# A change to a kernel

A Trainium2 kernel in raw Bass. Each change is traced through the code before it is run; then its result is given, and at the end why.

## The inputs

From the reference program:

~~~python
D_MODEL = 1024
BATCH = 1
SEQ = 1024
DEPTH = 1
HEAD_DIM = 64
ATTN_HEADS = 8
ATTN_KV_HEADS = 2
ATTN_GROUP = ATTN_HEADS // ATTN_KV_HEADS
WINDOW = 128
ATTN_WIDTH = ATTN_HEADS * HEAD_DIM
ATTN_KV_WIDTH = ATTN_KV_HEADS * HEAD_DIM
RET_HEADS = 4
RET_HEAD_DIM = 128
RET_WIDTH = RET_HEADS * RET_HEAD_DIM
RET_CHUNK = 128
PEER_HEADS = 8
PEER_N_KEYS = 128
PEER_N_EXPERTS = PEER_N_KEYS * PEER_N_KEYS
PEER_QUERY_DIM = 256
PEER_HALF_DIM = PEER_QUERY_DIM // 2
PEER_TOPK = 16
PEER_BLOCK = 128
DEEPNORM_ALPHA = (2 * DEPTH) ** 0.25
DEEPNORM_BETA = (8 * DEPTH) ** -0.25
LN_EPS = 1e-5
GN_EPS = 1e-5
IN_SPLITS = (ATTN_WIDTH, ATTN_KV_WIDTH, ATTN_KV_WIDTH, RET_WIDTH, RET_WIDTH, RET_WIDTH, RET_WIDTH, D_MODEL, D_MODEL)
IN_WIDTH = sum(IN_SPLITS)
V_COLUMN_GROUPS = (2, 5)
kernel_name = "hybrid_swa_retention_peer_deepnorm"
_drawn_inputs = setup_inputs
def setup_inputs(seed: int = 0) -> dict:
    key = jax.random.key(seed)
    ks = jax.random.split(key, 16)
    f32 = jnp.float32
    def normal(k, shape, scale):
        return jax.random.normal(k, shape, f32) * scale
    col_scale = np.concatenate([np.full((w,), DEEPNORM_BETA if i in V_COLUMN_GROUPS else 1.0, np.float32)
                                for i, w in enumerate(IN_SPLITS)])
    return {
        "x": normal(ks[0], (BATCH, SEQ, D_MODEL), 1.0),
        "w_in": normal(ks[1], (DEPTH, D_MODEL, IN_WIDTH), D_MODEL ** -0.5) * jnp.asarray(col_scale),
        "attn_sinks": normal(ks[2], (DEPTH, ATTN_HEADS), 0.5),
        "ret_gn_gain": 1.0 + normal(ks[3], (DEPTH, RET_WIDTH), 0.02),
        "w_attn_branch": normal(ks[4], (DEPTH, ATTN_WIDTH, D_MODEL), DEEPNORM_BETA * ATTN_WIDTH ** -0.5),
        "w_ret_branch": normal(ks[5], (DEPTH, RET_WIDTH, D_MODEL), DEEPNORM_BETA * RET_WIDTH ** -0.5),
        "w_out": normal(ks[6], (DEPTH, D_MODEL, D_MODEL), DEEPNORM_BETA * D_MODEL ** -0.5),
        "ln_mix_gain": 1.0 + normal(ks[7], (DEPTH, D_MODEL), 0.02),
        "ln_mix_bias": normal(ks[8], (DEPTH, D_MODEL), 0.02),
        "w_peer_query": normal(ks[9], (DEPTH, D_MODEL, PEER_HEADS * PEER_QUERY_DIM), D_MODEL ** -0.5),
        "peer_sub_keys": normal(ks[10], (DEPTH, 2, PEER_N_KEYS, PEER_HALF_DIM), PEER_HALF_DIM ** -0.5),
        "peer_down": normal(ks[11], (DEPTH, PEER_N_EXPERTS, D_MODEL), D_MODEL ** -0.5),
        "peer_up": normal(ks[12], (DEPTH, PEER_N_EXPERTS, D_MODEL), DEEPNORM_BETA),
        "ln_ffn_gain": 1.0 + normal(ks[13], (DEPTH, D_MODEL), 0.02),
        "ln_ffn_bias": normal(ks[14], (DEPTH, D_MODEL), 0.02),
    }
def setup_inputs(seed=0):
    import zlib
    import numpy as np
    out = dict(_drawn_inputs(seed))
    spreads = {}
    factors = {'attn_sinks': 4.683, 'ret_gn_gain': 5.16, 'ln_ffn_gain': 2.741, 'ln_ffn_bias': 2.873}
    for name, (base, spread) in spreads.items():
        noise = np.random.default_rng([zlib.crc32(name.encode()), seed]).standard_normal(out[name].shape)
        drawn = base * np.exp(spread * noise) if base else spread * noise
        out[name] = __import__('jax').numpy.asarray(drawn.astype(out[name].dtype))
    for name, factor in factors.items():
        out[name] = (out[name] * factor).astype(out[name].dtype)
    return out
~~~

## The kernel

This version passes the check below. Parts that the changes do not touch are left out, as marked.

~~~python
from contextlib import ExitStack
import concourse.bass as bass
import numpy as np
from concourse import mybir
F32 = mybir.dt.float32
U32 = mybir.dt.uint32
ALU = mybir.AluOpType
ACT = mybir.ActivationFunctionType
AX = mybir.AxisListType.X
P = 128
D = 1024
KD = D // P
S = 1024
TILES = 2
NT = TILES * P
BLOCKS = S // NT
HD, KVH, GROUP = 64, 2, 4
AH = KVH * GROUP
RH = 4
PH, TOPK, NK = 8, 16, 128
SLOTS = PH * TOPK
ALPHA = float(2.0 ** 0.25)
EPS = 1e-5
FAR = 1.0e30
LOWEST = -3.0e38
RING = 8
PAIR = 2
GROUPS = TILES * SLOTS // PAIR
TGROUPS = SLOTS // PAIR
WRING = 3
BANKS = 6
PARTS = (
    [("kv",), ("qa", 0), ("qa", 1), ("scores", 0, 0), ("qr", 0), ("turn", 0, 0), ("scores", 0, 1),
     ("qr", 1), ("pv", 0, 0), ("turn", 0, 1), ("scores", 1, 0), ("kr", 0), ("pv", 0, 1), ("turn", 1, 0),
     ("scores", 1, 1), ("kr", 1), ("pv", 1, 0), ("turn", 1, 1), ("vr", 0), ("pv", 1, 1), ("vr", 1),
     ("gr", 0), ("ret_scores", 0), ("gr", 1), ("ret_out", 0), ("gate", 0), ("ret_turn", 0),
     ("ret_scores", 1), ("gate", 1), ("ret_out", 1), ("ret_turn", 1)]
    + [p for m in range(0, KD, 2)
       for p in ([("gate", m), ("gate", m + 1)] if m else []) + [("branch", m), ("branch", m + 1)]]
    + [("out", n) for n in range(4)] + [("norm", 0), ("x1turn", 0), ("norm", 1), ("x1turn", 1)]
    + [p for h in range(PH) for p in (("query", h), ("halves", h))]
    + [("pick", 0, s) for s in range(6)] + [("publish",)] + [("pick", 1, s) for s in range(6)]
)
PAIRS = [p for p in PARTS if p[0] in ("kv", "qa", "qr", "kr", "vr", "gr", "gate", "out", "query")
         or (p[0] == "branch" and p[1] % 2 == 0)]
PAIR_AT = {p: n for n, p in enumerate(PAIRS)}
for _m in range(1, KD, 2):
    PAIR_AT[("branch", _m)] = PAIR_AT[("branch", _m - 1)]
USES = []
for _p in PARTS:
    _n = {"scores": 2, "turn": 2, "ret_scores": 2, "ret_out": 2, "x1turn": 2, "norm": 0, "pick": 0, "publish": 0}
    USES += [(*_p, i) for i in range(_n.get(_p[0], 1))]
USE_AT = {u: n for n, u in enumerate(USES)}
LAST_USE = [USE_AT[(p[0], p[1] + 1, 0) if p[0] == "branch" else (*p, 0)] for p in PAIRS]
BANK_USES = [len(range(b, len(USES), BANKS)) for b in range(BANKS)]
BUF_PAIRS = [len(range(b, len(PAIRS), WRING)) for b in range(WRING)]
C_IDENT, C_DIST, C_RMASK, C_QDEC, C_KDEC, C_IOTA, C_END = np.cumsum([0, P, 2 * P, RH * P, RH * P, RH, TOPK]).tolist()
R_MG, R_MB, R_FG, R_FB, R_GN, R_SINK, R_END = np.cumsum([0, D, D, D, D, RH * P, AH]).tolist()
def log_gammas():
    return np.log1p(-(2.0 ** (-5.0 - np.arange(RH, dtype=np.float32)))).astype(np.float32)
def constants():
    c = np.zeros((P, C_END), np.float32)
# ... lines 63 to 74 left out
def build(nc, xT_d, xn_d, w_d, keys_d, const_d, par_d, rows_d, out_d):
    slopes = [float(2.0 ** (-8.0 * (h + 1) / AH)) for h in range(AH)]
    chunk_decay = [float(np.exp(np.float32(P) * g)) for g in log_gammas()]
    with ExitStack() as ctx:
        def sb(name, shape, dt=F32):
            return ctx.enter_context(nc.sbuf_tensor(name, shape, dt))
        def sem(name):
            return ctx.enter_context(nc.semaphore(name))
        ps = ctx.enter_context(nc.psum_tensor("ps", [P, 8, 512], F32))
# ... lines 84 to 92 left out
        keys = sb("keys", [P, 2, NK])
        weights = sb("weights", [P, WRING, 2, KD, P])
        rows = sb("rows", [P, RING, 2, D])
        xT = sb("xT", [P, KD, NT])
        x1n = sb("x1n", [P, TILES, D])
        qrT = x1n[:, 0, :].rearrange("p (h n) -> p h n", h=RH)
        krT = x1n[:, 1, :].rearrange("p (h n) -> p h n", h=RH)
        kT = sb("kT", [P, 3, P])
        v = sb("v", [P, 3, P])
        qT = sb("qT", [P, GROUP, NT])
        vr = sb("vr", [P, TILES, RH * P])
        swish = sb("swish", [P, TILES, RH * P])
        gates = sb("gates", [P, 2, 2, NT])
        pick8k = sb("pick8k", [P, 2, D])
        probs = pick8k[:, 0, :].rearrange("p (j s) -> p j s", j=GROUP)
        probsT = pick8k[:, 1, :].rearrange("p (k n) -> p k n", k=2)
        cand = pick8k[:, :, :].rearrange("p a b -> p (a b)").rearrange("p (h c) -> p h c", h=PH)
        attnT = sb("attnT", [P, GROUP, NT])
        retT = sb("retT", [P, RH, NT])
        maskedT = sb("maskedT", [P, RH * P])
        kd = sb("kd", [P, RH * P])
        qd = sb("qd", [P, RH, P])
        ret = sb("ret", [P, RH * P])
        state = sb("state", [P, RH * P])
        merged = sb("merged", [P, KD, NT])
        onehot = merged[:, :, :].rearrange("p a b -> p (a b)").rearrange("p (s a) -> p s a", a=TOPK)
        queryT = sb("queryT", [P, 2, NT])
        small = sb("small", [P, 32])
        stats = sb("stats", [P, RH, 6])
        mv = sb("mv", [P, RH, 2])
        rstd = sb("rstd", [P, RH])
        variance = sb("variance", [P, RH])
        roottmp = sb("roottmp", [P, RH])
        rest = sb("rest", [P, 2, TOPK * TOPK])
        val = maskedT[:, :].rearrange("p (t a h k) -> p t a h k", t=TILES, a=2, h=PH)
        idx = kd[:, :].bitcast(U32).rearrange("p (t a h k) -> p t a h k", t=TILES, a=2, h=PH)
        idxf, posf = (qd[:, 2 * i:2 * i + 2, :] for i in range(2))
        part_e = ret[:, 0:2 * SLOTS].rearrange("p (a s) -> p a s", a=2)
        posu = ret[:, 2 * SLOTS:].bitcast(U32).rearrange("p (a s) -> p a s", a=2)
        topv = sb("topv", [P, PH, TOPK])
        topp = sb("topp", [P, SLOTS], U32)
        gsum = sb("gsum", [P, 2, PH])
        expert_next = sb("expert_next", [P, TILES, SLOTS], U32)
        gate_next = sb("gate_next", [P, TILES, SLOTS])
        expert = sb("expert", [P, TILES, SLOTS], U32)
        gate = sb("gate", [P, TILES, SLOTS])
        x1 = sb("x1", [P, TILES, D])
        hdot = sb("hdot", [P, 2, PAIR])
        hact = sb("hact", [P, 2, PAIR])
        diag = sb("diag", [P, 2, PAIR, P])
        y = sb("y", [P, D])
        fstats = sb("fstats", [P, 2, 6])
# ... lines 145 to 157 left out
        published = sem("published")
        gathered = [sem(f"gathered{b}") for b in range(RING)]
        dots_done, gelu_done, diag_ready = sem("dots_done"), sem("gelu_done"), sem("diag_ready")
        up_done, acc_read = sem("up_done"), sem("acc_read")
# ... lines 162 to 164 left out
        def at(b, per, n):
            return b * per + n
        def started(b):
            return not isinstance(b, int) or b > 0
        def filled(b, *use):
            return at(b, len(USES), USE_AT[use] + 1)
        def bank_no(*use):
            return USE_AT[use] % BANKS
        def bank_of(*use):
            return ps[:, bank_no(*use), :]
        def free(b, *use):
            return at(b, BANK_USES[bank_no(*use)], USE_AT[use] // BANKS + 1)
        def stands(b, *uses):
            last = {bank_no(*u): u for u in sorted(uses, key=USE_AT.get)}
            return [(emptied[n], free(b, *u) + 1) for n, u in last.items()]
        def settle(eng):
            eng.sem_inc(passed[eng is pool_engine], 1)
        def spread(g, mix, done):
            goal = min(len(PARTS), (g + 1) * len(PARTS) // (GROUPS - 6) + 1)
            while done[0] < goal:
                next(mix)
                done[0] += 1
        block = ctx.enter_context(nc.Block())
        @block.sync
        def _(sp):
            sp.dma_start(const[:, :], const_d).then_inc(const_landed, 16)
            def loads(b):
                if started(b):
                    sp.wait_ge(bank_full, at(b, len(USES), 0))
                sp.dma_start(xT[:, :, :], xT_d[bass.ds(b, 1)].rearrange("b p k n -> (b p) k n")).then_inc(xT_landed, 16)
                for n, pair in enumerate(PAIRS):
                    if n >= WRING:
                        sp.wait_ge(bank_full, at(b, len(USES), LAST_USE[n - WRING] + 1))
                    elif started(b):
                        last = max(m for m in range(len(PAIRS)) if m % WRING == n)
                        sp.wait_ge(bank_full, at(b - 1, len(USES), LAST_USE[last] + 1))
                    sp.dma_start(weights[:, n % WRING].rearrange("p u k c -> p (u k c)"),
                                 w_d[n]).then_inc(landed[n % WRING], 16)
                    if isinstance(b, int) and n == 0:
                        sp.dma_start(par[:, :], par_d).then_inc(const_landed, 16)
                        sp.dma_start(keys[:, :, :], keys_d).then_inc(const_landed, 16)
                    if pair == ("gate", 5):
                        sp.wait_ge(bank_full, filled(b, "ret_turn", 1, 0))
                        sp.dma_start(x1n[:, :, :],
                                     xn_d[bass.ds(b, 1)].rearrange("b p t d -> (b p) t d")).then_inc(xn_landed, 16)
            loads(0)
            with sp.Fori(1, BLOCKS) as b:
                loads(b)
        @block.gpsimd
        def _(pool):
            def gathers(b):
                for g in range(GROUPS):
                    t, s0 = g // TGROUPS, (g % TGROUPS) * PAIR
                    if g % TGROUPS == 0:
                        pool.wait_ge(published, at(b, TILES, t + 1))
                    if started(b) or g >= RING // PAIR:
                        pool.wait_ge(up_done, at(b, GROUPS, g - RING // PAIR + 1))
                        settle(pool)
                    for i in range(PAIR):
                        buf = (g * PAIR + i) % RING
                        pool.indirect_dma_start(
                            out=rows[:, buf].rearrange("p a d -> p (a d)"), out_offset=None, in_=rows_d,
                            in_offset=bass.IndirectOffsetOnAxis(ap=expert[:, t, s0 + i:s0 + i + 1], axis=0),
                        ).then_inc(gathered[buf], 16)
            gathers(0)
            with pool.Fori(1, BLOCKS) as b:
                gathers(b)
        @block.scalar
        def _(act):
            def copy(out, use, b, scale=1.0, part=None):
                act.wait_ge(bank_full, filled(b, *use))
                bank = bank_of(*use)
                act.activation(out, bank if part is None else bank[part], ACT.Copy, scale=scale).then_inc(emptied[bank_no(*use)], 1)
            def mixer(b):
                for part in PARTS:
                    kind, *pos = part
                    if kind == "qa":
                        i = pos[0]
                        copy(qT[:, 2 * i:2 * i + 2, :].rearrange("p j n -> p (j n)"), (*part, 0), b, HD ** -0.5)
                    elif kind in ("qr", "kr"):
                        i = pos[0]
                        if part == ("qr", 0) and started(b):
                            act.wait_ge(published, at(b, TILES, 0))
                        to = qrT if kind == "qr" else krT
                        copy(to[:, 2 * i:2 * i + 2, :].rearrange("p j n -> p (j n)"), (*part, 0), b,
                             P ** -0.5 if kind == "qr" else 1.0)
                    elif kind == "scores":
                        c, h = pos
                        n = c * KVH + h
                        lo = P if isinstance(b, int) and b == 0 and c == 0 else 0
                        act.wait_ge(max_ready, at(b, 2 * KVH, n + 1))
                        for j in range(GROUP):
                            act.activation(probs[:, j, lo:], probs[:, j, lo:], ACT.Exp, bias=small[:, 4 + j:5 + j],
                                           accum_out=small[:, 12 + j:13 + j])
                        act.activation(small[:, 16:20], small[:, 8:12], ACT.Exp).then_inc(exp_done, 1)
                    elif kind == "turn":
                        c, h = pos
                        for k in range(2):
                            copy(probsT[:, k, :], (*part, k), b)
                    elif kind == "pv":
                        c, h = pos
                        half = slice(HD * h, HD * h + HD)
                        act.wait_ge(bank_full, filled(b, *part, 0))
                        bank = bank_of(*part, 0)
                        act.activation(attnT[half, :, c * P:c * P + P],
                                             bank[half].rearrange("p (j n) -> p j n", j=GROUP), ACT.Copy).then_inc(emptied[bank_no(*part, 0)], 1)
                    elif kind in ("gr", "gate"):
                        n = pos[0]
                        act.wait_ge(bank_full, filled(b, *part, 0))
                        bank = bank_of(*part, 0)
                        if kind == "gate":
                            for bank_emptied, turn in stands(b, ("branch", n - 2, 0) if n >= 2 else ("gr", n, 0)):
                                act.wait_ge(bank_emptied, turn)
                        elif started(b):
                            for bank_emptied, turn in stands(b - 1, ("branch", KD - 2 + n, 0)):
                                act.wait_ge(bank_emptied, turn)
                        ins = act.activation(gates[:, n % 2].rearrange("p a n -> p (a n)"), bank, ACT.Exp, scale=-1.0)
                        if kind == "gate":
# ... lines 283 to 285 left out
                    elif kind == "ret_turn":
                        c = pos[0]
                        act.wait_ge(bank_full, filled(b, *part, 0))
                        bank = bank_of(*part, 0)
                        act.activation(retT[:, :, c * P:c * P + P],
                                             bank.rearrange("p (h n) -> p h n", h=RH), ACT.Copy).then_inc(emptied[bank_no(*part, 0)], 1)
                    elif kind == "x1turn":
                        t = pos[0]
                        for i in range(2):
                            act.wait_ge(bank_full, filled(b, *part, i))
                            bank = bank_of(*part, i)
                            act.activation(xT[:, 4 * i:4 * i + 4, t * P:t * P + P],
                                                 bank.rearrange("p (k n) -> p k n", k=4), ACT.Copy).then_inc(emptied[bank_no(*part, i)], 1)
                    elif kind == "query":
                        copy(queryT[:, :, :].rearrange("p a n -> p (a n)"), (*part, 0), b)
                    elif kind == "pick" and pos[1] == 5:
                        t = pos[0]
                        act.wait_ge(gdiff_ready, at(b, TILES, t + 1))
                        act.activation(topv[:, :, :], topv[:, :, :], ACT.Exp).then_inc(gexp_done, 1)
                    yield
            def peer(b, mix):
                done = [0]
                for g in range(GROUPS):
                    act.wait_ge(dots_done, at(b, GROUPS, g + 1))
                    if g > 1:
                        act.wait_ge(diag_ready, at(b, GROUPS, g - 1))
                    act.activation(hact[:, g % 2, :], hdot[:, g % 2, :], ACT.Gelu).then_inc(gelu_done, 1)
                    if mix:
                        spread(g, mix, done)
                    if g == TGROUPS + 12:
                        store(b, 0)
                store(b, 1)
            def store(b, t):
                act.wait_ge(out_ready, at(b, TILES, t + 1))
                act.dma_start(out_d[bass.ds(b, 1), t].rearrange("b p d -> (b p) d"), y[:, :]).then_inc(stored, 16)
            act.sem_inc(stored, 16)
            act.wait_ge(const_landed, 48)
            for _ in mixer(0):
                pass
            with act.Fori(0, BLOCKS - 1) as b:
                peer(b, mixer(b + 1))
            peer(BLOCKS - 1, None)
            act.wait_ge(stored, 16 * (TILES * BLOCKS + 1))
        @block.tensor
        def _(pe):
            def mixer(b):
                for part in PARTS:
                    kind, *pos = part
                    if part in PAIR_AT:
                        n = PAIR_AT[part]
                        if kind != "branch" or pos[0] % 2 == 0:
                            pe.wait_ge(landed[n % WRING], at(b, 16 * BUF_PAIRS[n % WRING], 16 * (n // WRING + 1)))
                        w = weights[:, n % WRING]
                    if part == ("kv",):
                        pe.wait_ge(xT_landed, at(b, 16, 16))
                    last = None
                    if kind in ("qa", "qr", "kr", "gate", "query", "kv", "vr", "gr"):
                        if part == ("query", 0):
                            for bank_emptied, turn in stands(b, *(("x1turn", t, i) for t in range(TILES) for i in range(2))):
# ... lines 345 to 474 left out
                    elif kind == "halves":
# ... lines 476 to 480 left out
                        for t in range(TILES):
                            for half in range(2):
                                last = pe.matmul(bank[:, (t * 2 + half) * P:(t * 2 + half + 1) * P],
                                                 queryT[:, half, t * P:t * P + P], keys[:, half, :],
                                                 start=True, stop=True)
                        last.then_inc(bank_full, 1)
                    yield
            def up(b, g):
                t, s0 = g // TGROUPS, (g % TGROUPS) * PAIR
                if g == TGROUPS:
                    pe.wait_ge(acc_read, at(b, TILES, 1))
                pe.wait_ge(diag_ready, at(b, GROUPS, g + 1))
                for i in range(PAIR):
                    buf = (g * PAIR + i) % RING
                    for n in range(2):
                        last = pe.matmul(acc[:, n * 512:n * 512 + 512], diag[:, g % 2, i, :],
                                         rows[:, buf, 1, n * 512:n * 512 + 512],
                                         start=s0 + i == 0, stop=s0 + i == SLOTS - 1, skip_group_check=True)
                last.then_inc(up_done, 1)
            def peer(b, mix):
                done = [0]
                for g in range(GROUPS):
                    if mix:
                        spread(g, mix, done)
                    if g:
                        up(b, g - 1)
                up(b, GROUPS - 1)
            pe.wait_ge(const_landed, 48)
            for _ in mixer(0):
                pass
            with pe.Fori(0, BLOCKS - 1) as b:
                peer(b, mixer(b + 1))
            peer(BLOCKS - 1, None)
        @block.vector
        def _(dve):
            per_mixer = [0]
            def at_step(b, n):
                return b * per_mixer[0] + n
            def mixer(b):
                chain = 0
                def count():
                    nonlocal chain
                    chain += 1
                    return at_step(b, chain)
                def top16(vals, ids, src, scratch):
                    dve.max(vals[:, 0:8], src).then_inc(mix_step, 1)
                    dve.wait_ge(mix_step, count())
                    settle(dve)
                    dve.max_index(ids[:, 0:8], vals[:, 0:8], src)
                    dve.match_replace(scratch, vals[:, 0:8], src, LOWEST).then_inc(mix_step, 1)
                    dve.wait_ge(mix_step, count())
                    settle(dve)
                    dve.max(vals[:, 8:16], scratch).then_inc(mix_step, 1)
                    dve.wait_ge(mix_step, count())
                    settle(dve)
                    return dve.max_index(ids[:, 8:16], vals[:, 8:16], scratch)
                for part in PARTS:
                    kind, *pos = part
                    first = isinstance(b, int) and b == 0
                    if kind == "kv":
                        dve.wait_ge(bank_full, filled(b, *part, 0))
                        bank = bank_of(*part, 0)
                        dve.tensor_copy(kT[:, 0, :], kT[:, 2, :])
                        dve.tensor_copy(v[:, 0, :], v[:, 2, :]).then_inc(mix_step, 1)
                        dve.wait_ge(mix_step, count())
                        dve.tensor_copy(kT[:, 1:3, :].rearrange("p a n -> p (a n)"), bank[:, 0:NT])
                        dve.tensor_copy(v[:, 1:3, :].rearrange("p a n -> p (a n)"), bank[:, NT:]).then_inc(emptied[bank_no(*part, 0)], 1)
                    elif kind == "scores":
                        c, h = pos
                        lo = P if first and c == 0 else 0
                        for i in range(2):
                            dve.wait_ge(bank_full, filled(b, *part, i))
# ... lines 553 to 558 left out
                        for bank_emptied, turn in stands(b, (*part, 0), (*part, 1)):
                            dve.wait_ge(bank_emptied, turn)
                        dve.tensor_reduce(small[:, 0:4], probs[:, :, lo:], AX, ALU.max).then_inc(mix_step, 1)
                        dve.wait_ge(mix_step, count())
                        sinks = par[:, R_SINK + h * GROUP:R_SINK + (h + 1) * GROUP]
                        dve.tensor_tensor(small[:, 0:4], small[:, 0:4], sinks, ALU.max).then_inc(mix_step, 1)
                        dve.wait_ge(mix_step, count())
                        dve.tensor_scalar(small[:, 4:8], small[:, 0:4], -1.0, None, ALU.mult)
# ... lines 567 to 582 left out
                    elif kind == "gr":
# ... lines 584 to 587 left out
                        dve.wait_ge(swish_exp, at(b, 2, i + 1))
                        dve.tensor_scalar(e, e, 1.0, None, ALU.add).then_inc(mix_step, 1)
                        dve.wait_ge(mix_step, count())
                        dve.reciprocal(e, e).then_inc(mix_step, 1)
# ... lines 592 to 599 left out
                    elif kind == "gate":
# ... lines 601 to 603 left out
                        e = gates[:, m % 2].rearrange("p a n -> p (a n)")
                        dve.tensor_scalar(e, e, 1.0, None, ALU.add).then_inc(mix_step, 1)
                        dve.wait_ge(mix_step, count())
                        dve.reciprocal(e, e).then_inc(mix_step, 1)
# ... lines 608 to 621 left out
                    elif kind == "ret_out":
# ... lines 623 to 641 left out
                        for bank_emptied, turn in stands(b, (*part, 0), ("gr", 0, 0), ("gr", 1, 0)):
                            dve.wait_ge(bank_emptied, turn)
                        dve.tensor_tensor(ret[:, :], ret[:, :], swish[:, c, :], ALU.mult).then_inc(ret_ready, 1)
                        dve.wait_ge(bank_full, filled(b, *part, 1))
                        bank = bank_of(*part, 1)
# ... lines 647 to 699 left out
                    elif kind == "pick":
                        t, s = pos
                        if s == 0:
# ... lines 703 to 705 left out
                            dve.tensor_tensor(
                                cand.rearrange("p h (i j) -> p h i j", i=TOPK),
                                val[:, t, 0].unsqueeze(3).to_broadcast([P, PH, TOPK, TOPK]),
                                val[:, t, 1].unsqueeze(2).to_broadcast([P, PH, TOPK, TOPK]), ALU.add).then_inc(mix_step, 1)
                            dve.wait_ge(mix_step, count())
                            dve.tensor_copy(idxf[:, :, :], idx[:, t].rearrange("p a h k -> p a (h k)")).then_inc(mix_step, 1)
# ... lines 712 to 721 left out
                        elif s in (3, 4):
                            a = s - 3
                            dve.tensor_scalar(posu[:, a, :], topp[:, :], *((4, None, ALU.logical_shift_right)
                                                   if a == 0 else (TOPK - 1, None, ALU.bitwise_and))).then_inc(mix_step, 1)
                            dve.wait_ge(mix_step, count())
                            dve.tensor_copy(posf[:, a, :], posu[:, a, :]).then_inc(mix_step, 1)
                            dve.wait_ge(mix_step, count())
                            dve.tensor_tensor(onehot, posf[:, a, :].unsqueeze(2).to_broadcast([P, SLOTS, TOPK]),
                                                   iota.unsqueeze(1).to_broadcast([P, SLOTS, TOPK]), ALU.is_equal).then_inc(mix_step, 1)
                            dve.wait_ge(mix_step, count())
                            hot = onehot.rearrange("p (h s) a -> p h s a", h=PH)
                            ids = idxf[:, a, :].rearrange("p (h a) -> p h a", h=PH)
                            dve.tensor_tensor(hot, hot, ids.unsqueeze(2).to_broadcast([P, PH, TOPK, TOPK]), ALU.mult).then_inc(mix_step, 1)
                            dve.wait_ge(mix_step, count())
                            dve.tensor_reduce(part_e[:, a, :], onehot, AX, ALU.add).then_inc(mix_step, 1)
                            dve.wait_ge(mix_step, count())
                        else:
# ... lines 739 to 742 left out
                            dve.tensor_tensor(topv[:, :, :], topv[:, :, :],
                                              gsum[:, 0, :].unsqueeze(2).to_broadcast([P, PH, TOPK]),
                                              ALU.subtract).then_inc(gdiff_ready, 1)
                            dve.wait_ge(gexp_done, at(b, TILES, t + 1))
                            dve.tensor_reduce(gsum[:, 0, :], topv[:, :, :], AX, ALU.add).then_inc(mix_step, 1)
                            dve.wait_ge(mix_step, count())
                            dve.reciprocal(gsum[:, 1, :], gsum[:, 0, :]).then_inc(mix_step, 1)
                            dve.wait_ge(mix_step, count())
                            dve.tensor_tensor(gate_next[:, t, :].rearrange("p (h k) -> p h k", h=PH), topv[:, :, :],
                                                   gsum[:, 1, :].unsqueeze(2).to_broadcast([P, PH, TOPK]), ALU.mult).then_inc(mix_step, 1)
                            dve.wait_ge(mix_step, count())
                    elif kind == "publish":
                        publish(0)
                    yield
                per_mixer[0] = per_mixer[0] or chain
                assert chain == per_mixer[0]
            def inverse_root(step, count, out, var, tmp):
                dve.tensor_scalar(var, var, EPS, None, ALU.add).then_inc(step, 1)
                dve.wait_ge(step, count())
                dve.tensor_scalar(tmp.bitcast(U32), var.bitcast(U32), 1, None, ALU.logical_shift_right).then_inc(step, 1)
                dve.wait_ge(step, count())
                dve.tensor_scalar(out.bitcast(U32), tmp.bitcast(U32), -1.0, float(0x5F3759DF), ALU.mult, ALU.add).then_inc(step, 1)
                dve.wait_ge(step, count())
                for _ in range(3):
                    dve.scalar_tensor_tensor(out=tmp, in0=out, scalar=-0.5, in1=out, op0=ALU.mult, op1=ALU.mult).then_inc(step, 1)
                    dve.wait_ge(step, count())
                    dve.tensor_tensor(tmp, tmp, var, ALU.mult).then_inc(step, 1)
                    dve.wait_ge(step, count())
                    dve.scalar_tensor_tensor(out=out, in0=tmp, scalar=1.5, in1=out, op0=ALU.add, op1=ALU.mult).then_inc(step, 1)
                    dve.wait_ge(step, count())
            def publish(t):
                dve.tensor_copy(gate[:, t, :], gate_next[:, t, :])
                dve.tensor_copy(x1[:, t, :], x1n[:, t, :])
                dve.tensor_copy(expert[:, t, :], expert_next[:, t, :]).then_inc(published, 1)
            def finish(b, t):
                n = 0
                def count():
                    nonlocal n
                    n += 1
                    return at(b, FIN_STEPS * TILES, FIN_STEPS * t + n)
                dve.wait_ge(up_done, at(b, GROUPS, TGROUPS * (t + 1)))
                dve.wait_ge(stored, at(b, 16 * TILES, 16 * (t + 1)))
                dve.scalar_tensor_tensor(out=y[:, :], in0=x1[:, t, :], scalar=ALPHA, in1=acc,
# ... lines 786 to 792 left out
                dve.bn_aggr(fmv[:, :], fstats[:, :, :].rearrange("p a s -> p (a s)")).then_inc(fin_step, 1)
                dve.wait_ge(fin_step, count())
                inverse_root(fin_step, count, frstd[:, :], fmv[:, 1:2], roottmp[:, 0:1])
                dve.tensor_scalar(y[:, :], y[:, :], fmv[:, 0:1], frstd[:, 0:1], ALU.subtract, ALU.mult).then_inc(fin_step, 1)
                dve.wait_ge(fin_step, count())
                dve.tensor_tensor(y[:, :], y[:, :], par[:, R_FG:R_FB], ALU.mult).then_inc(fin_step, 1)
                dve.wait_ge(fin_step, count())
                dve.tensor_tensor(y[:, :], y[:, :], par[:, R_FB:R_GN], ALU.add).then_inc(out_ready, 1)
                assert n == FIN_STEPS
            FIN_STEPS = 16
            def dots(b, g):
                t = g // TGROUPS
                for i in range(PAIR):
                    s = g * PAIR + i
                    buf = s % RING
                    dve.wait_ge(gathered[buf], at(b, 16 * TILES * SLOTS // RING, 16 * (s // RING + 1)))
                    ins = dve.tensor_tensor_reduce(rows[:, buf, 0, :], rows[:, buf, 0, :], x1[:, t, :], 1.0, 0.0,
                                                   ALU.mult, ALU.add, hdot[:, g % 2, i:i + 1])
                ins.then_inc(dots_done, 1)
            def diagonals(b, g):
                t, s0 = g // TGROUPS, (g % TGROUPS) * PAIR
                dve.wait_ge(gelu_done, at(b, GROUPS, g + 1))
                if g > 1:
                    dve.wait_ge(up_done, at(b, GROUPS, g - 1))
                for i in range(PAIR):
                    ins = dve.tensor_scalar(diag[:, g % 2, i, :], ident, hact[:, g % 2, i:i + 1],
                                            gate[:, t, s0 + i:s0 + i + 1], ALU.mult, ALU.mult)
                ins.then_inc(diag_ready, 1)
            def peer(b, mix):
                publish(1)
                done = [0]
                for g in range(GROUPS):
                    dots(b, g)
                    if g:
                        diagonals(b, g - 1)
                    if mix:
                        spread(g - 1, mix, done)
                    if g == TGROUPS + 1:
                        finish(b, 0)
                diagonals(b, GROUPS - 1)
                finish(b, 1)
            dve.wait_ge(const_landed, 48)
            for bank in range(BANKS):
                dve.sem_inc(emptied[bank], 1)
            dve.memset(small[:, :], 0.0)
# ... lines 838 to 841 left out
            dve.wait_ge(state_zeroed, 1)
            for _ in mixer(0):
                pass
            with dve.Fori(0, BLOCKS - 1) as b:
                peer(b, mixer(b + 1))
            peer(BLOCKS - 1, None)
def kernel(**inputs):
# ... lines 849 to 855 left out
    qa, ka, va, qr, kr, vr, gr, ga, gb = (a["w_in"][0][:, splits[i]:splits[i + 1]] for i in range(9))
    def unit(w):
        return w.reshape(-1, P, P).transpose(1, 0, 2)
# ... lines 859 to 862 left out
    def col(w, n):
        return unit(w[:, n * P:(n + 1) * P])
    def pair(p):
        kind, i = p[0], p[1] if len(p) > 1 else 0
        if kind == "kv":
            return col(ka, 0), col(va, 0)
        if kind == "gate":
            return col(ga, i), col(gb, i)
        if kind == "branch":
            return tuple(_np.concatenate([col(wa, m), col(wr, m)], axis=1) for m in (i, i + 1))
        w = {"qa": qa, "qr": qr, "kr": kr, "vr": vr, "gr": gr, "out": wo, "query": wq}[kind]
        return col(w, 2 * i), col(w, 2 * i + 1)
# ... lines 875 to 888 left out
    args = [nc.dram_tensor(k, v.shape, _mybir.dt.from_np(v.dtype), kind="ExternalInput").ap()
            for k, v in arrays.items()]
    out = nc.dram_tensor("out_dram", (BLOCKS, TILES, P, D), F32, kind="ExternalOutput").ap()
# ... lines 892 to 895 left out
~~~

## The check

Each version is built for the chip and then run in the instruction-level simulator with its race detector on. The run must end, and the outputs must be finite and agree with the reference within bounds. A version can fail by a data race, a semaphore race, a deadlock, NaN or inf, wrong values, a read of memory that it has not written, or a refusal by the build. The simulator fills memory that was never written with NaN and refuses most reads of bytes that still belong to an earlier tile.

## Change 1, to the kernel above

~~~diff
--- before.py
+++ after.py
@@ -23,10 +23,13 @@
 EPS = 1e-5
 FAR = 1.0e30
 LOWEST = -3.0e38
-RING = 8
+RING = 10
 PAIR = 2
 GROUPS = TILES * SLOTS // PAIR
 TGROUPS = SLOTS // PAIR
+_ROUNDS = -(-GROUPS // (RING // PAIR))
+_SHORT = _ROUNDS * (RING // PAIR) - GROUPS
+PLACE = [j for r in range(_ROUNDS) for j in range(RING // PAIR - ((r + 1) * _SHORT // _ROUNDS > r * _SHORT // _ROUNDS))]
 WRING = 3
 BANKS = 6
 PARTS = (
@@ -39,8 +42,9 @@
        for p in ([("gate", m), ("gate", m + 1)] if m else []) + [("branch", m), ("branch", m + 1)]]
     + [("out", n) for n in range(4)] + [("norm", 0), ("x1turn", 0), ("norm", 1), ("x1turn", 1)]
     + [p for h in range(PH) for p in (("query", h), ("halves", h))]
-    + [("pick", 0, s) for s in range(6)] + [("publish",)] + [("pick", 1, s) for s in range(6)]
+    + [("pick", 0, s) for s in range(6)] + [("publish",)]
 )
+TAIL = tuple(("pick", 1, s) for s in range(6))
 PAIRS = [p for p in PARTS if p[0] in ("kv", "qa", "qr", "kr", "vr", "gr", "gate", "out", "query")
          or (p[0] == "branch" and p[1] % 2 == 0)]
 PAIR_AT = {p: n for n, p in enumerate(PAIRS)}
@@ -99,31 +103,31 @@
         krT = x1n[:, 1, :].rearrange("p (h n) -> p h n", h=RH)
         kT = sb("kT", [P, 3, P])
         v = sb("v", [P, 3, P])
-        qT = sb("qT", [P, GROUP, NT])
         vr = sb("vr", [P, TILES, RH * P])
-        swish = sb("swish", [P, TILES, RH * P])
         gates = sb("gates", [P, 2, 2, NT])
         pick8k = sb("pick8k", [P, 2, D])
         probs = pick8k[:, 0, :].rearrange("p (j s) -> p j s", j=GROUP)
         probsT = pick8k[:, 1, :].rearrange("p (k n) -> p k n", k=2)
         cand = pick8k[:, :, :].rearrange("p a b -> p (a b)").rearrange("p (h c) -> p h c", h=PH)
         attnT = sb("attnT", [P, GROUP, NT])
-        retT = sb("retT", [P, RH, NT])
+        retT = pick8k[:, 1, :].rearrange("p (h n) -> p h n", h=RH)
         maskedT = sb("maskedT", [P, RH * P])
         kd = sb("kd", [P, RH * P])
         qd = sb("qd", [P, RH, P])
         ret = sb("ret", [P, RH * P])
         state = sb("state", [P, RH * P])
         merged = sb("merged", [P, KD, NT])
+        qT = merged[:, 0:GROUP, :]
+        swish = merged[:, GROUP:, :].rearrange("p a b -> p (a b)").rearrange("p (t n) -> p t n", t=TILES)
         onehot = merged[:, :, :].rearrange("p a b -> p (a b)").rearrange("p (s a) -> p s a", a=TOPK)
-        queryT = sb("queryT", [P, 2, NT])
+        queryT = attnT[:, 0:2, :]
         small = sb("small", [P, 32])
         stats = sb("stats", [P, RH, 6])
         mv = sb("mv", [P, RH, 2])
         rstd = sb("rstd", [P, RH])
         variance = sb("variance", [P, RH])
         roottmp = sb("roottmp", [P, RH])
-        rest = sb("rest", [P, 2, TOPK * TOPK])
+        rest = vr[:, 0, :].rearrange("p (a c) -> p a c", a=2)
         val = maskedT[:, :].rearrange("p (t a h k) -> p t a h k", t=TILES, a=2, h=PH)
         idx = kd[:, :].bitcast(U32).rearrange("p (t a h k) -> p t a h k", t=TILES, a=2, h=PH)
         idxf, posf = (qd[:, 2 * i:2 * i + 2, :] for i in range(2))
@@ -177,10 +181,19 @@
         def stands(b, *uses):
             last = {bank_no(*u): u for u in sorted(uses, key=USE_AT.get)}
             return [(emptied[n], free(b, *u) + 1) for n, u in last.items()]
+        def buffer(g, i):
+            return PLACE[g] * PAIR + i
+        def arrived(b, g):
+            return at(b, 16 * PLACE.count(PLACE[g]), 16 * PLACE[:g + 1].count(PLACE[g]))
+        def used_before(b, g):
+            n = max([m for m in range(g) if PLACE[m] == PLACE[g]], default=None)
+            if n is None:
+                return at(b, GROUPS, max(m for m in range(GROUPS) if PLACE[m] == PLACE[g]) + 1 - GROUPS) if started(b) else None
+            return at(b, GROUPS, n + 1)
         def settle(eng):
             eng.sem_inc(passed[eng is pool_engine], 1)
         def spread(g, mix, done):
-            goal = min(len(PARTS), (g + 1) * len(PARTS) // (GROUPS - 6) + 1)
+            goal = min(len(PARTS), max(0, g - len(TAIL) + 1) * len(PARTS) // (GROUPS - len(TAIL) - 4))
             while done[0] < goal:
                 next(mix)
                 done[0] += 1
@@ -217,11 +230,11 @@
                     t, s0 = g // TGROUPS, (g % TGROUPS) * PAIR
                     if g % TGROUPS == 0:
                         pool.wait_ge(published, at(b, TILES, t + 1))
-                    if started(b) or g >= RING // PAIR:
-                        pool.wait_ge(up_done, at(b, GROUPS, g - RING // PAIR + 1))
+                    if used_before(b, g) is not None:
+                        pool.wait_ge(up_done, used_before(b, g))
                         settle(pool)
                     for i in range(PAIR):
-                        buf = (g * PAIR + i) % RING
+                        buf = buffer(g, i)
                         pool.indirect_dma_start(
                             out=rows[:, buf].rearrange("p a d -> p (a d)"), out_offset=None, in_=rows_d,
                             in_offset=bass.IndirectOffsetOnAxis(ap=expert[:, t, s0 + i:s0 + i + 1], axis=0),
@@ -235,16 +248,16 @@
                 act.wait_ge(bank_full, filled(b, *use))
                 bank = bank_of(*use)
                 act.activation(out, bank if part is None else bank[part], ACT.Copy, scale=scale).then_inc(emptied[bank_no(*use)], 1)
-            def mixer(b):
-                for part in PARTS:
+            def mixer(b, parts=PARTS):
+                for part in parts:
                     kind, *pos = part
                     if kind == "qa":
                         i = pos[0]
+                        if i == 0 and started(b):
+                            act.wait_ge(published, at(b, TILES, 0))
                         copy(qT[:, 2 * i:2 * i + 2, :].rearrange("p j n -> p (j n)"), (*part, 0), b, HD ** -0.5)
                     elif kind in ("qr", "kr"):
                         i = pos[0]
-                        if part == ("qr", 0) and started(b):
-                            act.wait_ge(published, at(b, TILES, 0))
                         to = qrT if kind == "qr" else krT
                         copy(to[:, 2 * i:2 * i + 2, :].rearrange("p j n -> p (j n)"), (*part, 0), b,
                              P ** -0.5 if kind == "qr" else 1.0)
@@ -305,11 +318,14 @@
                     yield
             def peer(b, mix):
                 done = [0]
+                tail = mixer(b, TAIL)
                 for g in range(GROUPS):
                     act.wait_ge(dots_done, at(b, GROUPS, g + 1))
                     if g > 1:
                         act.wait_ge(diag_ready, at(b, GROUPS, g - 1))
                     act.activation(hact[:, g % 2, :], hdot[:, g % 2, :], ACT.Gelu).then_inc(gelu_done, 1)
+                    if g < len(TAIL):
+                        next(tail)
                     if mix:
                         spread(g, mix, done)
                     if g == TGROUPS + 12:
@@ -328,8 +344,8 @@
             act.wait_ge(stored, 16 * (TILES * BLOCKS + 1))
         @block.tensor
         def _(pe):
-            def mixer(b):
-                for part in PARTS:
+            def mixer(b, parts=PARTS):
+                for part in parts:
                     kind, *pos = part
                     if part in PAIR_AT:
                         n = PAIR_AT[part]
@@ -491,7 +507,7 @@
                     pe.wait_ge(acc_read, at(b, TILES, 1))
                 pe.wait_ge(diag_ready, at(b, GROUPS, g + 1))
                 for i in range(PAIR):
-                    buf = (g * PAIR + i) % RING
+                    buf = buffer(g, i)
                     for n in range(2):
                         last = pe.matmul(acc[:, n * 512:n * 512 + 512], diag[:, g % 2, i, :],
                                          rows[:, buf, 1, n * 512:n * 512 + 512],
@@ -513,15 +529,12 @@
             peer(BLOCKS - 1, None)
         @block.vector
         def _(dve):
-            per_mixer = [0]
-            def at_step(b, n):
-                return b * per_mixer[0] + n
-            def mixer(b):
-                chain = 0
+            def mixer(b, parts=PARTS):
+                chain = 0 if parts is PARTS else MIX_STEPS
                 def count():
                     nonlocal chain
                     chain += 1
-                    return at_step(b, chain)
+                    return at(b, MIX_STEPS + TAIL_STEPS, chain)
                 def top16(vals, ids, src, scratch):
                     dve.max(vals[:, 0:8], src).then_inc(mix_step, 1)
                     dve.wait_ge(mix_step, count())
@@ -534,7 +547,7 @@
                     dve.wait_ge(mix_step, count())
                     settle(dve)
                     return dve.max_index(ids[:, 8:16], vals[:, 8:16], scratch)
-                for part in PARTS:
+                for part in parts:
                     kind, *pos = part
                     first = isinstance(b, int) and b == 0
                     if kind == "kv":
@@ -753,9 +766,9 @@
                             dve.wait_ge(mix_step, count())
                     elif kind == "publish":
                         publish(0)
+                    if part == parts[-1]:
+                        assert chain == (MIX_STEPS if parts is PARTS else MIX_STEPS + TAIL_STEPS), chain
                     yield
-                per_mixer[0] = per_mixer[0] or chain
-                assert chain == per_mixer[0]
             def inverse_root(step, count, out, var, tmp):
                 dve.tensor_scalar(var, var, EPS, None, ALU.add).then_inc(step, 1)
                 dve.wait_ge(step, count())
@@ -799,13 +812,12 @@
                 dve.wait_ge(fin_step, count())
                 dve.tensor_tensor(y[:, :], y[:, :], par[:, R_FB:R_GN], ALU.add).then_inc(out_ready, 1)
                 assert n == FIN_STEPS
-            FIN_STEPS = 16
+            MIX_STEPS, TAIL_STEPS, FIN_STEPS = 247, 42, 16
             def dots(b, g):
                 t = g // TGROUPS
                 for i in range(PAIR):
-                    s = g * PAIR + i
-                    buf = s % RING
-                    dve.wait_ge(gathered[buf], at(b, 16 * TILES * SLOTS // RING, 16 * (s // RING + 1)))
+                    buf = buffer(g, i)
+                    dve.wait_ge(gathered[buf], arrived(b, g))
                     ins = dve.tensor_tensor_reduce(rows[:, buf, 0, :], rows[:, buf, 0, :], x1[:, t, :], 1.0, 0.0,
                                                    ALU.mult, ALU.add, hdot[:, g % 2, i:i + 1])
                 ins.then_inc(dots_done, 1)
@@ -819,12 +831,16 @@
                                             gate[:, t, s0 + i:s0 + i + 1], ALU.mult, ALU.mult)
                 ins.then_inc(diag_ready, 1)
             def peer(b, mix):
-                publish(1)
                 done = [0]
+                tail = mixer(b, TAIL)
                 for g in range(GROUPS):
                     dots(b, g)
                     if g:
                         diagonals(b, g - 1)
+                    if g < len(TAIL):
+                        next(tail)
+                    elif g == len(TAIL):
+                        publish(1)
                     if mix:
                         spread(g - 1, mix, done)
                     if g == TGROUPS + 1:
~~~

### Trace

1. The hunks in order.
 - Constants: `RING` 8→10, new `PLACE` table of group to buffer pair.
 - `PARTS` loses the six `("pick", 1, s)`; they become `TAIL`.
 - SBUF: `qT` and `swish` become halves of `merged`; `retT` becomes `pick8k[:, 1]`; `queryT` becomes `attnT[:, 0:2]`; `rest` becomes `vr[:, 0]`.
 - Helpers `buffer`, `arrived`, `used_before`; a new goal in `spread`.
 - Pool: new `up_done` target and buffer.
 - Act: the `published` wait moves from `("qr", 0)` to `qa` 0; the tail runs in `peer`.
 - PE: `buffer(g, i)`; a `parts` argument.
 - DVE: fixed `MIX_STEPS`/`TAIL_STEPS` for `mix_step`; `arrived`; the tail at g 0..5; `publish(1)` at g = 6.

2. `PLACE`. GROUPS = 128, five pairs, `_ROUNDS` = 26, `_SHORT` = 2. The short test is true at r = 12 (26//26 > 24//26) and r = 25 (2 > 1). Length is 24·5 + 2·4 = 128. Round 12 is g 60..63, so g = 64 is place 0 again; round 25 is g 124..127. Places 0..3 have 26 uses, place 4 has 24. Buffers run 0..9, matching `rows` and the ten `gathered` semaphores.

3. Can a gather overwrite rows still in use? First trip, b = 0: g 0..4 get `None`; g = 5 waits `up_done` >= 1, and `up(0)` used place 0. Middle: g = 64 has predecessor 60, so it waits for 61. With b started, g = 4 has last use m = 123 and waits for b·128 − 4, which is `up(123)` of the earlier block; g = 0 waits for b·128 − 3, `up(124)`. `up` waits `diag_ready`, which follows `dots` on DVE, so the in-place write of half 0 is covered too.

4. Is `arrived` right? For g = 5, place 0: b·416 + 32. For g = 123, place 4: b·384 + 384, and the next block's g = 4 waits for (b+1)·384 + 16. One gather per buffer semaphore is in flight, which is what the Trainium skill asks of DMA semaphores; the full multiple of 16 is awaited each time.

5. SBUF space. `rows` grows by 2·8192 = 16384 bytes per partition. Removed: `qT` 4096, `swish` 4096, `retT` 4096, `queryT` 2048, `rest` 2048, sum 16384. The net is 0 bytes. Shapes: 4·256 = 1024 for `qT`, `swish` 2·512 = 1024, `retT` 4·256 = 1024 in a 1024 row, `rest` 2·256 = 512 in `vr[:, 0]`. All fit.

6. `spread`. `PARTS` now has 31 + 14 + 4 + 4 + 16 + 7 = 76 entries. The goal is max(0, g−5)·76//118. At g = 6 it is 0, at g = 7 it is 1, at g = 123 it is 76. DVE's last call is `spread(126)`, PE and Act reach 127, so every generator finishes. DVE runs `publish` at its g = 124, after `finish(b, 0)` at 65 and after all t = 0 gathers were awaited by `dots`, so `expert[:, 0]` and `x1[:, 0]` are free.

7. Does the tail deadlock? DVE at g = 5 does `dots(5)`, then `diagonals(4)`, which needs `gelu_done` 5 from Act's g = 4; then pick 5 raises `gdiff_ready` to 2b+2 and awaits `gexp_done`. Act at g = 5 needs `dots_done` 6 and `diag_ready` 4, both already reached, then its sixth `next(tail)` performs the Exp. PE has no pick work, as `USES` gives it 0. The counts run tile 0, tile 1, next block's tile 0, so `at(b, TILES, t + 1)` still matches.

8. Can the interleave deadlock through gathers? A part in slot G runs on PE before `up(G-1)`, on DVE after `dots(G+1)`. The gather of G+1 needs at latest `up(G-3)` (distance 4 across a short round), and PE has issued `up(G-2)` by then. `diagonals(G)` needs `up(G-2)` too and gelu G, which Act issues before its part. At the tile change, `finish(b, 0)` wants `up(63)`, which PE issues at 64, before the `acc_read` wait at 65. No cycle. Gather 64 wants `publish(1)`, reached at g = 6.

9. `mix_step`. Mixer 0 covers 1..247, tail 248..289, mixer(b+1) starts at (b+1)·289 + 1. These follow DVE program order. The asserts need 247 and 42 real steps; some of those steps lie in left-out lines, so the totals cannot be formed. The visible pick steps (2 + 24 for eight `top16` calls if each pick has one per head, 10, 3) stay below 42, so nothing printed contradicts it.

10. `qT` on `merged`. Who else touches those bytes? `onehot` on DVE (pick 0 and the tail), earlier `out` matmuls, later `branch` writes. Act now waits `published` >= 2b before `qa` 0; that count is reached by `publish(1)` of the previous block, after the tail's reductions were awaited through `mix_step`. `out` reads were followed by DVE `bank_full` waits before that. The last `qT` read is `scores 1 1`, whose fills DVE awaits long before `branch 0`. Slots: Act reaches `qa` 0 at g = 9, DVE publishes at g = 6, so the wait is met.

11. `swish` in `merged[:, 4:]`. DVE consumes it in `ret_out 1`, ahead of every branch; it is rewritten in `gr` after the tail on the same engine. Distinct from `qT` by index.

12. `retT` over `probsT`/`cand`. Act writes `retT` after `bank_full` for `ret_turn`, which PE raises after `pv 1 1`; the Trainium skill states matmuls finish in program order, so the `probsT` reads are done. PE reads `retT` in the branches, well before `cand` is written in pick 0. In the next block `turn` writes `probsT` behind the `qa` wait, so the tail's `cand` reads are over.

13. `queryT` in `attnT`. The copy awaits the query fill, later in PE order than every branch read; `query h+1` also follows `halves h`. The next `pv` write awaits its own fill, beyond `halves 7`.

14. `rest` in `vr[:, 0]`. PE's last `vr` read is in `ret_out 1`, whose second use DVE awaits before `halves`. The tail ends at g = 5; the next `vr` part starts later, and Act's printed branches do not write `vr`.

15. The moved `publish(1)`. `x1n[:, 1]` must survive until g = 6: `krT` and the `xn` load come later, the former behind the `qa` wait, the latter behind `ret_turn` of the next block. `val`, `idx`, `posf`, `part_e` lie in `maskedT`, `kd`, `qd`, `ret`; no printed Act branch writes them, and DVE reaches them only from g = 8 on. The t = 1 uses of `x1`, `gate` and `expert` start at g = 64 behind `published` 2b+2.

16. Weighing. No printed line yields a fault. The riskiest access is Act writing `qT` into `merged` while DVE's tail uses `onehot`; it closes by `act.wait_ge(published, at(b, TILES, 0))` at `qa` 0. What remains open is the step constants and left-out users of the moved names. The forecast is a pass.

Verdict before the run: it passes the check (chance of passing: 88 in 100).

### Result

The version passed the check.

## Why change 1 passed

A near version failed with a data race:

~~~text
RaceCondition: Single-core race (core 0)
WRITE(rows) without proper synchronization with prior op WRITE(rows) that updates gathered0 to 416, but this WRITE only waited on gathered0 >= 400. Both are SDMA packets (numbered per (queue, engine) ring, over the whole run, in the order their producers registered them): prior is packets on SWDGE queue 0 (qPoolDynamic) engines 0,1,2,3,4,5,6,7,8,9,10,11,12,13,14,15 (#250 on engine 0); current is packets on SWDGE queue 0 (qPoolDynamic) engines 0,1,2,3,4,5,6,7,8,9,10,11,12,13,14,15 (#256 on engine 0): same ring (engine 0), but no packet from #250 up to (not including) #256 carries DMB or WB, and [cut]
[cut]
~~~

From that version to this one:

~~~diff
--- before.py
+++ after.py
@@ -28,4 +28,7 @@
 GROUPS = TILES * SLOTS // PAIR
 TGROUPS = SLOTS // PAIR
+_ROUNDS = -(-GROUPS // (RING // PAIR))
+_SHORT = _ROUNDS * (RING // PAIR) - GROUPS
+PLACE = [j for r in range(_ROUNDS) for j in range(RING // PAIR - ((r + 1) * _SHORT // _ROUNDS > r * _SHORT // _ROUNDS))]
 WRING = 3
 BANKS = 6
@@ -179,4 +182,13 @@
             last = {bank_no(*u): u for u in sorted(uses, key=USE_AT.get)}
             return [(emptied[n], free(b, *u) + 1) for n, u in last.items()]
+        def buffer(g, i):
+            return PLACE[g] * PAIR + i
+        def arrived(b, g):
+            return at(b, 16 * PLACE.count(PLACE[g]), 16 * PLACE[:g + 1].count(PLACE[g]))
+        def used_before(b, g):
+            n = max([m for m in range(g) if PLACE[m] == PLACE[g]], default=None)
+            if n is None:
+                return at(b, GROUPS, max(m for m in range(GROUPS) if PLACE[m] == PLACE[g]) + 1 - GROUPS) if started(b) else None
+            return at(b, GROUPS, n + 1)
         def settle(eng):
             eng.sem_inc(passed[eng is pool_engine], 1)
@@ -219,9 +231,9 @@
                     if g % TGROUPS == 0:
                         pool.wait_ge(published, at(b, TILES, t + 1))
-                    if started(b) or g >= RING // PAIR:
-                        pool.wait_ge(up_done, at(b, GROUPS, g - RING // PAIR + 1))
+                    if used_before(b, g) is not None:
+                        pool.wait_ge(up_done, used_before(b, g))
                         settle(pool)
                     for i in range(PAIR):
-                        buf = (g * PAIR + i) % RING
+                        buf = buffer(g, i)
                         pool.indirect_dma_start(
                             out=rows[:, buf].rearrange("p a d -> p (a d)"), out_offset=None, in_=rows_d,
@@ -496,5 +508,5 @@
                 pe.wait_ge(diag_ready, at(b, GROUPS, g + 1))
                 for i in range(PAIR):
-                    buf = (g * PAIR + i) % RING
+                    buf = buffer(g, i)
                     for n in range(2):
                         last = pe.matmul(acc[:, n * 512:n * 512 + 512], diag[:, g % 2, i, :],
@@ -805,7 +817,6 @@
                 t = g // TGROUPS
                 for i in range(PAIR):
-                    s = g * PAIR + i
-                    buf = s % RING
-                    dve.wait_ge(gathered[buf], at(b, 16 * TILES * SLOTS // RING, 16 * (s // RING + 1)))
+                    buf = buffer(g, i)
+                    dve.wait_ge(gathered[buf], arrived(b, g))
                     ins = dve.tensor_tensor_reduce(rows[:, buf, 0, :], rows[:, buf, 0, :], x1[:, t, :], 1.0, 0.0,
                                                    ALU.mult, ALU.add, hdot[:, g % 2, i:i + 1])
~~~

The weak place is the seam between blocks. A block has 128 groups, and with RING = 10 the five buffer pairs do not divide them.

The near version used `(g * PAIR + i) % RING` with a target of `g - RING // PAIR + 1`. Slot 250 (g = 125) was the 26th gather into buffer 0, bringing `gathered0` to 416. The next block's slot 256 (its g = 0) went to buffer 0 again, but waited only for `up_done` 128 − 4 = 124, so only through `up(123)`. By then DVE had surely seen just slot 240, the 25th gather: 400. The message gives 416, 400, #250 and #256, which match.

Now `PLACE` shortens rounds 12 and 25 to four groups; each block starts at place 0, as it did in the near version. `used_before` looks up the true last user: g = 0 waits for 128 − 3 = 125, `up(124)`. That follows `diag_ready` and `dots(124)`, whose `arrived` awaits the full 416.

The near version's period, 4096 // 10 = 409, also matched no buffer (416 or 400); that fault is not run. The first kernel was protected because 8 divides 256.

Rule: give a gather into a reused buffer an awaited chain from the previous gather's full increment. The message shows it, and the Trainium skill's DMA page says one queue does not order two DMAs.

On a chip. No chip run of this version is shown, and a pass in the simulator leaves that open.

The trace in hindsight. Step 3 decided it: it ran the short round (g = 64 waits for 61) and the block seam (125 for g = 0, 124 for g = 4). Step 4 added the per-place totals, 416 and 384. Step 9 could not total the step constants; the passed asserts settle 247 and 42. Steps 9 to 14 lean in part on left-out lines: the `top16` calls, the PE reads of `qT`, `retT`, `vr` and `merged`, and the writers of `swish`. The run raised nothing against those aliases in the simulator. Step 16 named `qT` over `onehot` as riskiest; the near run shows the ring seam was at least as exposed, and step 3 had closed it.

To carry over. When a ring's size changes so that it no longer divides the uses per loop trip, run the last uses of one trip against the first of the next, and check each buffer's reuse wait and its semaphore total per trip.
